# A change to a kernel

A Trainium2 kernel in raw Bass. Each change is traced through the code before it is run; then its result is given, and at the end why.

## The inputs

From the reference program:

~~~python
D_MODEL = 1024
BATCH = 1
SEQ = 512
DEPTH = 1
N_MIXERS = 4
N_SSD_LAYERS = (DEPTH + N_MIXERS - 1) // N_MIXERS
N_GLA_LAYERS = (DEPTH + N_MIXERS - 2) // N_MIXERS
N_RWKV_LAYERS = (DEPTH + N_MIXERS - 3) // N_MIXERS
N_S5_LAYERS = (DEPTH + N_MIXERS - 4) // N_MIXERS
DEEPNORM_ALPHA = (2 * DEPTH) ** 0.25
DEEPNORM_BETA = (8 * DEPTH) ** -0.25
LN_EPS = 1e-5
RMS_EPS = 1e-5
SSD_D_INNER = 2 * D_MODEL
SSD_HEAD_DIM = 64
SSD_N_HEADS = SSD_D_INNER // SSD_HEAD_DIM
SSD_N_GROUPS = 4
SSD_D_STATE = 128
SSD_CONV = 4
SSD_CHUNK = 64
SSD_CONV_DIM = SSD_D_INNER + 2 * SSD_N_GROUPS * SSD_D_STATE
SSD_IN_DIM = SSD_D_INNER + SSD_CONV_DIM + SSD_N_HEADS
GLA_N_HEADS = 4
GLA_D_K = D_MODEL // 2
GLA_D_V = D_MODEL
GLA_GATE_RANK = 16
GLA_TAU = 16.0
GLA_CHUNK = 64
GLA_IN_DIM = 2 * GLA_D_K + 2 * GLA_D_V + GLA_GATE_RANK
RWKV_HEAD_DIM = 64
RWKV_N_HEADS = D_MODEL // RWKV_HEAD_DIM
RWKV_DECAY_LORA = 64
RWKV_A_LORA = 64
RWKV_GATE_LORA = 160
RWKV_GN_EPS = 64e-5
TOP_K = 2
~~~

The reference program's inputs, by name, type and shape:

~~~text
x: float32 [1, 512, 1024]
c: float32 [1, 1024]
ada_w: float32 [1, 1024, 6144]
ada_b: float32 [1, 6144]
ln1_g: float32 [1, 1024]
ln1_b: float32 [1, 1024]
ln2_g: float32 [1, 1024]
ln2_b: float32 [1, 1024]
ssd_w_in: float32 [1, 1024, 5152]
ssd_conv_w: float32 [1, 4, 3072]
ssd_conv_b: float32 [1, 3072]
ssd_dt_bias: float32 [1, 32]
ssd_a_log: float32 [1, 32]
ssd_d: float32 [1, 32]
ssd_norm_g: float32 [1, 2048]
ssd_w_out: float32 [1, 2048, 1024]
gla_w_in: float32 [0, 1024, 3088]
gla_w_gate: float32 [0, 16, 512]
gla_b_gate: float32 [0, 512]
gla_norm_g: float32 [0, 1024]
gla_w_out: float32 [0, 1024, 1024]
rwkv_mu: float32 [0, 6, 1024]
rwkv_w_in: float32 [0, 3, 1024, 1024]
rwkv_w0: float32 [0, 1024]
rwkv_w_w1: float32 [0, 1024, 64]
rwkv_w_w2: float32 [0, 64, 1024]
rwkv_a0: float32 [0, 1024]
rwkv_w_a1: float32 [0, 1024, 64]
rwkv_w_a2: float32 [0, 64, 1024]
rwkv_w_g1: float32 [0, 1024, 160]
rwkv_w_g2: float32 [0, 160, 1024]
rwkv_k_k: float32 [0, 1024]
rwkv_k_a: float32 [0, 1024]
rwkv_r_k: float32 [0, 16, 64]
rwkv_gn_g: float32 [0, 1024]
rwkv_gn_b: float32 [0, 1024]
rwkv_w_out: float32 [0, 1024, 1024]
s5_w_in: float32 [0, 1024, 1024]
s5_a_re: float32 [0, 64, 64]
s5_a_im: float32 [0, 64, 64]
s5_log_dt: float32 [0, 64]
s5_b_re: float32 [0, 64, 64, 16]
s5_b_im: float32 [0, 64, 64, 16]
s5_c_re: float32 [0, 64, 16, 64]
s5_c_im: float32 [0, 64, 16, 64]
s5_d: float32 [0, 1024]
s5_w_glu: float32 [0, 1024, 2048]
s5_w_out: float32 [0, 1024, 1024]
moe_w_up: float32 [1, 16, 1024, 2048]
moe_w_down: float32 [1, 16, 1024, 1024]
router_w: float32 [1024, 16]
router_b: float32 [16]
~~~

## The kernel

This version passes the check below. Parts that the changes do not touch are left out, as marked.

~~~python
from contextlib import ExitStack
import numpy as np
import concourse.bass as bass
from concourse import mybir
F32 = mybir.dt.float32
F32R = mybir.dt.float32r
I32 = mybir.dt.int32
ALU = mybir.AluOpType
ACT = mybir.ActivationFunctionType
AX = mybir.AxisListType
ds = bass.ds
P = 128
D = 1024
T = 512
DC = D // P
TT = T // P
# ... lines 17 to 36 left out
AHEAD = 8
ROWS = 2 * T
BLOCKS = ROUNDS * E
def build(nc, x, c, ada_w, ada_b, ln1_g, ln1_b, ln2_g, ln2_b, w_in, conv_w, conv_b, dt_bias, a_log,
          d_skip, norm_g, w_out, w_up, w_down, router_w, router_b, out):
    ctx = ExitStack()
    with ctx:
# ... lines 44 to 60 left out
        before = place(P)
# ... lines 62 to 99 left out
        place = space(half, "raw", 2 * DC * D, F32)
        raw = place(2 * DC * D).rearrange("p (i n) -> p i n", i=DC)
# ... lines 102 to 165 left out
        hid = place(D)
        sgate = place(D)
        ylast = sgate
        pieces += [hid, sgate]
        ring_at = place.top[0]
        xt = place(TT * D).rearrange("p (t n) -> p t n", t=TT)
        lnr = place(2 * D).rearrange("p (a n) -> p a n", a=2)
        ring = [place(2 * D, at) for at in (ring_at + 10 * D, ring_at + 12 * D, ring_at, ring_at + 2 * D, ring_at + 6 * D, ring_at + 8 * D)]
        place.top[0] = ring_at + 14 * D
        lnr2 = ring[0].rearrange("p (a n) -> p a n", a=2)
        x1 = oacc
        h2f = [oacc[:, t, :] for t in range(TT)]
        xg = place(D)
        yblk = place(D)
        first = [lnr[:, 0, :], lnr[:, 1, :], ring[4][:, 0:D], ring[5][:, 0:D]]
        second = [xg, hid, ring[4][:, D:], ring[5][:, D:]]
        extra = place(4 * P).rearrange("p (t s) -> p t s", t=TT)
        xfull = yblk.rearrange("p (k s) -> p k s", k=DC)
        rb = place(E)
        nbf = place(2)
        tokl = place(2)
        tokt = place(2 * TT).rearrange("p (e t) -> p e t", e=2)
        r3 = lambda w, n=E: place(w * n).rearrange("p (t e) -> p t e", e=n)
        prob, mask, wts, pm = r3(TT), r3(TT), r3(TT), r3(TT)
        tab = place(TT * (BLOCKS + 2) * 5).rearrange("p (t b c) -> p t b c", t=TT, c=5)
        wslot = place(BLOCKS + 2)
        m0 = [mod_at]
        def r4(w, n=E):
            m0[0] += w * n
            return both(w * n, m0[0] - w * n)
        selp, rank, tie, order = (r4(TT).rearrange("p (t e) -> p t e", e=E) for _ in range(4))
        gsum, grank = (r4(TT, EG).rearrange("p (t e) -> p t e", e=EG) for _ in range(2))
        pairs = [r4(TT * EG).rearrange("p (n e j) -> p n e j", e=4, j=4) for _ in range(2)]
        red, red2, cnt = r4(TT, 1), r4(TT, 1), r4(1)
        cum = r4(TT + 1).rearrange("p (t e) -> p t e", e=E)
        place = space(half, "moe_r", 21200, F32R)
# ... lines 202 to 207 stand in the diff
        whi = place(TT * E).rearrange("p (t e) -> p t e", t=TT)
        place = space(half, "moe_i", 2 * (BLOCKS + 2) + 2, I32)
        idx = place(2 * (BLOCKS + 2)).rearrange("p (b c) -> p b c", c=2)
        gix = place(1)
        six = place(1)
        half.close()
        ps = ctx.enter_context(nc.psum_tensor("ps", [P, 8, 512], F32))
        bank = lambda i: ps[:, i, :]
        bank4 = lambda i: ps[:, i, :].rearrange("p (c t) -> p c t", c=4)
        def sems(names):
            return [sem(n) for n in names.split()]
        ld_c, ld_small, ld_x, ld_wdt, ld_bg, ld_ln, ld_r, ld_out = sems("ld_c ld_small ld_x ld_wdt ld_bg ld_ln ld_r ld_out")
        s_const, s_cact, s_adaA, s_modp, s_rowp, s_rowc = sems("s_const s_cact s_adaA s_modp s_rowp s_rowc")
        s_xtp, s_hraw, s_hinh, s_hinl, s_hinv = sems("s_xtp s_hraw s_hinh s_hinl s_hinv")
        s_dth, s_dtl, s_dtp, s_dtv, s_pre, s_prea = sems("s_dth s_dtl s_dtp s_dtv s_pre s_prea")
        s_tokp, s_tok, s_el = sems("s_tokp s_tok s_el")
        s_uh, s_ul, s_unit = sems("s_uh s_ul s_unit")
        s_cv0, s_tap, s_cv, s_silu, s_gtap, s_zc, s_zs = sems("s_cv0 s_tap s_cv s_silu s_gtap s_zc s_zs")
        s_cb, s_cbm, s_btr, s_btok, s_xtr, s_xdt, s_xw, s_gc = sems("s_cb s_cbm s_btr s_btok s_xtr s_xdt s_xw s_gc")
        s_st, s_stu, s_stm = sems("s_st s_stu s_stm")
        s_abc, s_seg, s_dec, s_e, s_m, s_ch = sems("s_abc s_seg s_dec s_e s_m s_ch")
        s_y, s_y1, s_yz, s_sq, s_sqs, s_ms = sems("s_y s_y1 s_yz s_sq s_sqs s_ms")
        s_var, s_sqrt, s_rs, s_yh, s_yl = sems("s_var s_sqrt s_rs s_yh s_yl")
        s_out, s_oacc, s_adau, s_bc, s_bcu = sems("s_out s_oacc s_adau s_bc s_bcu")
        s_adap, s_modt, s_rwp, s_rws, s_rwc, s_wo, s_prex, s_xfa, s_xfd, s_diag = sems("s_adap s_modt s_rwp s_rws s_rwc s_wo s_prex s_xfa s_xfd s_diag")
        s_n, s_fold, s_var1, s_sd1, s_shift, s_nrm, s_sum, s_lasth, s_lastl, s_row, s_done = sems("s_n s_fold s_var1 s_sd1 s_shift s_nrm s_sum s_lasth s_lastl s_row s_done")
        ld_zero, s_first, s_h2f, s_x1p, s_pool = sems("ld_zero s_first s_h2f s_x1p s_pool")
        s_h2t, s_h2tc, s_lg, s_mx, s_ex, s_mask, s_pos, s_nblk = sems("s_h2t s_h2tc s_lg s_mx s_ex s_mask s_pos s_nblk")
        s_wh, s_wl, s_wu = sems("s_wh s_wl s_wu")
        s_tab, s_tabc, s_sel, s_idxp, s_idx, s_gix, s_six, s_ready = sems("s_tab s_tabc s_sel s_idxp s_idx s_gix s_six s_ready")
        s_gate0, ld_h2, ld_g, ld_sc = sems("s_gate0 ld_h2 ld_g ld_sc")
        s_xgt, s_xeh, s_xel, s_gate, s_hid, s_hp, s_hTh, s_hTl, s_ye = sems("s_xgt s_xeh s_xel s_gate s_hid s_hp s_hTh s_hTl s_ye")
        ld_adaA = [sem(f"ld_adaA{i}") for i in range(DC)]
        ld_ada = [sem(f"ld_ada{i}") for i in range(2)]
        ld_u = [sem(f"ld_u{i}") for i in range(2)]
        ld_y = [sem(f"ld_y{i}") for i in range(TT)]
        ld_w = [sem(f"ld_w{i}") for i in range(RING)]
        ld_raw = [sem(f"ld_raw{i}") for i in range(2)]
        x_bank = lambda k: 1 + k % 6
        mod_bank = lambda p: (0, 7)[p % 2]
        column_half = lambda a, n: a.rearrange("p (a h n) -> p a h n", a=2, h=2)[:, :, n, :]
        fold_bank = (0, 4, 1, 0)
        x_ld = ld_u + ld_y
        x_tile_bank = lambda g, i: (0, 1, 2, 6, 7, 1)[i] if isinstance(g, int) and g == 0 else i % 2
        wo_bank = lambda i: (0, 1, 4)[i % 3]
        out_bank = lambda t: (6, 7, 2, 3)[t]
        turn_bank = lambda h: 6 + h % 2
        x_banks = (0, 6, 7, 1)
        row_bank = (2, 4, 6, 0)
        ctx.enter_context(nc.allow_non_contiguous_dma("columns of a few constants"))
        block = ctx.enter_context(nc.Block())
        def groups(run, body, last):
            with run.Fori(0, G - 1) as g:
                body(g)
# ... lines 262 to 267 stand in the diff
            return TU * g + (XU + i)
        def unit_x(g, i):
            return i if isinstance(g, int) and g == 0 else TU * g + (i - TU + XU + ZU)
        def unit_o(g, q, last):
            return TU * g + (XU + ZU + (0 if last else XU) + q)
        def moe_unit(b, i, first=False):
            return AHEAD + i if first else MU * b + (AHEAD + i - 4)
        part_slot = lambda i: (i + 2) % PARTS
        def moe_loads(b, i):
            return 16 * (MU // RING) * b + 16 * (i // RING)
        @block.sync
        def _(sp):
            sp.dma_start(ccol, c.rearrange("a (p k) -> p (a k)", k=DC)).then_inc(ld_c, 16)
            adaA_v = ada_w.rearrange("l (p k) n -> p (l k) n", k=DC)
            for k in range(DC):
                if k == DC - 1:
                    for t in range(TT):
                        sp.dma_start(oacc[:, t, :], x[0, t * P:(t + 1) * P, :]).then_inc(ld_x, 16)
                if k < DC - 1:
                    sp.dma_start(adaA[k], adaA_v[:, k, 0:2 * D]).then_inc(ld_adaA[k], 16)
                else:
                    for n in range(2):
                        sp.dma_start(column_half(adaA[k], n), column_half(adaA_v[:, k, 0:2 * D], n)).then_inc((ld_adaA[k], ld_ada[1])[n], 16)
            w_v = w_in.rearrange("l (k p) n -> p (l k) n", p=P)
            def load_tile(u, slot, col):
                sp.wait_ge(s_ul, u - 1)
                sp.dma_start(stage[:, slot, :].rearrange("p (k n) -> p k n", k=DC), w_v[:, :, ds(col, P)]).then_inc(ld_u[slot], 16)
            x_col = lambda g, i: g * NS + (COL_B, COL_C)[i] if i < XBC else g * GW + (COL_X + (i - XBC) * P)
            def load_x(g, i):
                load_tile(unit_x(g, i), i % 2, x_col(g, i))
            for i in range(NT):
                sp.dma_start(x_stage[i].rearrange("p (k n) -> p k n", k=DC), w_v[:, :, x_col(0, i):x_col(0, i) + P]).then_inc(x_ld[i], 16)
            wo_v = w_out.rearrange("l (g k p) n -> p (l g) k n", p=P, k=4)
            def ada_piece(g, k):
                sp.wait_ge(s_adau, DC * g + max(k, 1))
                sp.dma_start(ada[:, k % 2, :], adaA_v[:, k, ds(g * D + 2 * D, D)]).then_inc(ld_ada[k % 2], 16)
# ... lines 304 to 340 left out
                for i, row in enumerate((ln1_g, ln1_b)):
                    sp.dma_start(lnr[:, i, :], row[0:1, :].broadcast_to([P, D])).then_inc(ld_ln, 16)
                for k in range(3, DC - 2):
                    mod_piece(k)
            def turn(g):
                load_z = lambda i: load_tile(unit_z(g, i), i % 2, g * GW + i * P)
                load_z(0)
                load_z(1)
                load_bias(g)
                ada_piece(g, 0)
                ada_piece(g, 1)
                load_z(2)
                load_z(3)
                def load_o(q):
                    sp.wait_ge(s_ul, unit_o(g, q, False) - 1)
                    n, kk = q // 2, q % 2
                    sp.dma_start(stage[:, q % 2, :].rearrange("p (k n) -> p k n", k=2),
                                 wo_v[:, ds(g, 1), 2 * kk:2 * kk + 2, n * 512:(n + 1) * 512].rearrange("p a k n -> p (a k) n")).then_inc(ld_u[q % 2], 16)
                for i in range(NT):
                    load_x(g + 1, i)
                load_o(0)
                ada_piece(g, 2)
                load_o(1)
                ada_piece(g, 3)
                load_o(2)
                ada_piece(g, 4)
                ada_piece(g, 5)
                load_o(3)
                ada_piece(g, 6)
                ada_piece(g, 7)
            groups(sp, turn, lambda g: last_turn())
            up_v = w_up.rearrange("l e (k p) n -> (l e) p k n", p=P)
            dn_v = w_down.rearrange("l e (k p) n -> (l e) p k n", p=P)
            def load_up(e, i):
                sp.dma_start(ring[i % RING], up_v[ds(e, 1), :, i, :].rearrange("a p n -> p (a n)")).then_inc(ld_w[i % RING], 16)
            def load_down(e, j, last=False):
# ... lines 377 to 384 stand in the diff
            sp.wait_ge(s_adap, 3)
            for i in range(4):
                load_raw(i)
            sp.wait_ge(s_wo, TT)
            load_up(1, 4)
            load_up(1, 5)
            sp.wait_ge(s_wo, 2 * TT)
            mod_piece(DC - 2)
            mod_piece(DC - 1)
            load_up(1, 6)
            load_up(1, 7)
            sp.wait_ge(s_lg, 2 * TT)
            sp.wait_ge(s_rws, 5)
            sp.wait_ge(s_adap, DC - 1)
            for i in range(4, DC):
                load_raw(i)
            for t in range(TT):
# ... lines 402 to 409 stand in the diff
                for i in range(DC if isinstance(b, int) else RING, MU):
                    if isinstance(b, int) and i == DC:
                        sp.wait_ge(s_x1p, 2 * TT)
                    sp.wait_ge(s_wl, moe_unit(b, i) - RING + 1)
                    if i < DC:
                        load_up(up_e, i)
                    else:
                        load_down(dn_e, i - DC)
            def load_next(b, up_n):
                for i in range(RING):
                    sp.wait_ge(s_wl, moe_unit(b, MU + i) - RING + 1)
                    load_up(up_n, i)
            load_rest(1, 1, 0)
            load_next(1, 2)
            with sp.Fori(2, final) as b:
                load_rest(b, sp.snap(b % E), sp.snap((b + (E - 1)) % E))
                load_next(b, sp.snap((b + 1) % E))
            load_rest(final, E - 1, E - 2)
            for j in range(4):
                sp.wait_ge(s_wl, moe_unit(final, MU + j) - RING + 1)
                load_down(E - 1, j, True)
            sp.wait_ge(s_xgt, 2 * final + 2)
            sp.wait_ge(s_first, 1)
            for t in range(TT):
                if t == 1:
                    sp.wait_ge(s_hp, 2 * final + 4)
                elif t == 2:
                    sp.wait_ge(s_wl, moe_unit(final, MU))
                sp.dma_start(first[t], ydram[t * P:(t + 1) * P, :]).then_inc(ld_y[t], 16)
                sp.dma_start(second[t], ydram[T + t * P:T + (t + 1) * P, :]).then_inc(ld_y[t], 16)
                if t == 2:
                    sp.wait_ge(s_wl, moe_unit(final, MU + 1))
                    for i, row in enumerate((ln2_g, ln2_b)):
                        sp.dma_start(lnr2[:, i, :], row[0:1, :].broadcast_to([P, D])).then_inc(ld_ln, 16)
            for t in range(TT - 1):
                sp.wait_ge(s_sum, 2 * TT + t + 1)
# ... lines 446 to 451 left out
        def _(pool):
# ... lines 453 to 476 left out
            def unit_low(u, slot, to=None):
                to = wsplit[:, slot] if to is None else to
                pool.wait_ge(s_uh, u + 1)
                pool.tensor_tensor(to[:, 1, :], stage[:, slot, :], to[:, 0, :].bitcast(F32), ALU.subtract).then_inc(s_ul, 1)
            def open_low(i):
                pool.wait_ge(s_uh, i + 1)
                pool.tensor_tensor(open_part(i, 1), x_stage[i], open_part(i, 0).bitcast(F32), ALU.subtract).then_inc(s_ul, 1)
            pool.wait_ge(s_dth, 1)
            pool.tensor_tensor(dtsplit[1], wdt, dtsplit[0].bitcast(F32), ALU.subtract).then_inc(s_dtl, 1)
            open_low(0)
            for k in range(POOL_LOWS):
                pool.wait_ge(s_hinh, k + 1)
                pool.tensor_tensor(hin[:, 1, k, :], hraw[:, k % 4, :], hin[:, 0, k, :].bitcast(F32), ALU.subtract).then_inc(s_hinl, 1)
# ... lines 490 to 539 left out
                                        bounds_check=ROWS - 1, oob_is_err=False).then_inc(ld_sc, 16)
            pool.wait_ge(ld_zero, 32)
            pool.wait_ge(s_xgt, 2)
            select(1)
            pool.wait_ge(ld_h2, 16 * TT)
            gather(1)
            select(2)
            select(3)
            pool.wait_ge(s_tab, 2)
            pool.wait_ge(s_nblk, 1)
            final = pool.value_load(nblk_i[0:1, 1:2], min_val=E - 1, max_val=BLOCKS - 1)
            def turn(b):
                gather(b + 1)
                select(b + 3)
                scatter(b - 1, yblk)
            turn(1)
            with pool.Fori(2, final) as b:
                turn(b)
            def back_rows(e):
                for t in range(TT):
                    op = pool.tensor_scalar((sel, extra)[e][:, t, :], iota, tokt[:, e, t:t + 1], None, ALU.is_equal)
                op.then_inc(s_sel, 1)
            pool.wait_ge(s_idxp, final + 2)
            pool.tensor_copy(tokl, idx[:, ds(final - 1, 2), 0]).then_inc(s_pool, 1)
            pool.wait_ge(s_pool, 2)
            for t in range(TT):
                op = pool.tensor_scalar(tokt[:, :, t], tokl, float(-P * t), None, ALU.add)
            op.then_inc(s_pool, 1)
            pool.wait_ge(s_pool, 3)
            pool.wait_ge(s_sel, final + 3)
            pool.sem_inc(s_ready, 1)
            back_rows(0)
            back_rows(1)
            pool.wait_ge(s_x1p, 2 * TT)
            pool.wait_ge(ld_sc, 16 * final)
            pool.sem_inc(s_first, 1)
            pool.wait_ge(s_wl, moe_unit(final + 1, 0) + 1)
            pool.sem_inc(s_ready, 1)
            for t in range(TT):
                pool.wait_ge(ld_y[t], 48)
                pool.tensor_tensor(x1[:, t, :], x1[:, t, :], first[t], ALU.add).then_inc(s_sum, 1)
                pool.wait_ge(s_sum, 2 * t + 1)
                pool.tensor_tensor(x1[:, t, :], x1[:, t, :], second[t], ALU.add).then_inc(s_sum, 1)
            for t in range(TT - 1):
                pool.wait_ge(s_nrm, TT + t + 1)
                pool.tensor_tensor(first[t], first[t], lnr2[:, 1, :], ALU.add).then_inc(s_sum, 1)
        @block.scalar
        def _(act):
            act.sem_inc(s_e, 1)
            act.dma_start(rows[0:96, 0, :], conv_w.rearrange("a k (j p) -> (a k j) p", p=P)).then_inc(ld_small, 16)
            act.dma_start(rows[96:120, 0, :], conv_b.rearrange("a (j p) -> (a j) p", p=P)).then_inc(ld_small, 16)
            act.dma_start(rows[0:16, 1, :], norm_g.rearrange("a (j p) -> (a j) p", p=P)).then_inc(ld_small, 16)
            act.dma_start(rows[16:24, 1, :], ln1_g.rearrange("a (j p) -> (a j) p", p=P)).then_inc(ld_small, 16)
            act.dma_start(rows[24:32, 1, :], ln1_b.rearrange("a (j p) -> (a j) p", p=P)).then_inc(ld_small, 16)
            act.dma_start(rows[32:48, 1, :], ada_b[:, 0:2 * D].rearrange("a (j p) -> (a j) p", p=P)).then_inc(ld_small, 16)
            act.dma_start(dsrow[0:2, :], d_skip.rearrange("a (j two) -> two (a j)", two=2)).then_inc(ld_small, 16)
            act.dma_start(dtb[0:32, :], dt_bias.rearrange("a h -> h a")).then_inc(ld_small, 16)
            act.dma_start(aneg[0:32, :], a_log.rearrange("a h -> h a")).then_inc(ld_small, 16)
            act.dma_start(wdt, w_in.rearrange("l (k p) n -> p (l k) n", p=P)[:, :, COL_DT:COL_DT + 32]).then_inc(ld_wdt, 16)
            act.wait_ge(ld_c, 16)
            act.activation(cact, ccol, ACT.Silu).then_inc(s_cact, 1)
            def unit_high(u, slot, nth):
                act.wait_ge(ld_u[slot], 16 * nth)
                act.wait_ge(s_unit, u - 1)
                act.activation(wsplit[:, slot, 0, :], stage[:, slot, :], ACT.Identity).then_inc(s_uh, 1)
            def open_high(i):
                act.wait_ge(x_ld[i], 16)
                if i >= 3:
                    act.wait_ge(s_unit, i - 2)
                act.activation(open_part(i, 0), x_stage[i], ACT.Identity).then_inc(s_uh, 1)
            act.wait_ge(ld_wdt, 16)
            act.activation(dtsplit[0], wdt, ACT.Identity).then_inc(s_dth, 1)
            open_high(0)
            for k in range(DC):
                act.wait_ge(s_hraw, k + 1)
                act.activation(hin[:, 0, k, :], hraw[:, k % 4, :], ACT.Identity).then_inc(s_hinh, 1)
            open_high(1)
            open_high(2)
            def turn_unit(g, i):
                unit_high(TU * g + (XU + i), i % 2, TU // 2 * g + (2 + i // 2))
            def conv0(g, i):
# ... lines 621 to 625 left out
                act.activation(conv[:, i % 2, :], bank(x_tile_bank(g, i)), ACT.Identity, bias=gtaps[:, 4, i:i + 1],
# ... lines 627 to 631 left out
            def zcopy(g, i):
                act.wait_ge(s_unit, unit_z(g, i) + 1)
                act.activation(yT[:, i, :], bank(i % 2), ACT.Identity).then_inc(s_zc, 1)
# ... lines 635 to 645 left out
            def y_high(g, q):
                act.activation(ysplit[:, 0, q, :], yT[:, q, :], ACT.Identity, scale=gnd[:, 0, q:q + 1]).then_inc(s_yh, 1)
            def turn(g, last):
                turn_unit(g, 1)
                act.wait_ge(s_btr, g + 1)
                act.activation(btok, bank4(5), ACT.Identity).then_inc(s_btok, 1)
# ... lines 652 to 698 left out
                if last:
                    act.wait_ge(s_abc, HG * G)
                    for i in (6, 7):
                        act.wait_ge(ld_u[i % 2], 16 * (TU // 2 * g + (2 + i // 2)))
                        act.activation(wlate[i - 6][:, 0, :], stage[:, i % 2, :], ACT.Identity).then_inc(s_uh, 1)
# ... lines 704 to 714 left out
            act.activation(dtv[0][0:32], ps[0:32, 3, :], ACT.Identity, bias=dtb[0:32]).then_inc(s_prea, 1)
# ... lines 716 to 729 left out
            act.activation(ysplit[0:32, 0, 1, :], stk[0:32], ACT.Identity).then_inc(s_prea, 1)
# ... lines 731 to 738 left out
            for g in range(G):
                act.activation(acg[0:64, g, :], ysplit[0:64, 0, 1, :].bitcast(F32), ACT.Identity, scale=gmask[0:64, g:g + 1]).then_inc(s_prea, 1)
# ... lines 741 to 753 left out
            def half_rows(h):
# ... lines 755 to 757 left out
                act.activation(preT[h % 4], bank4(turn_bank(h)), ACT.Identity).then_inc(s_h2tc, 1)
# ... lines 759 to 761 left out
            def fold_diagonals():
# ... lines 763 to 765 left out
                for a, col in enumerate((rowa, rowb)):
                    for k in range(DC):
                        op = act.activation(diag[a][:, k, :], ident, ACT.Identity, scale=col[:, k:k + 1])
                    op.then_inc(s_diag, 1)
            def fold_copy(i):
                act.wait_ge(s_rws, 2 + i)
                n = i % 2
                act.activation(modr[:, 2 - i // 2, n * 512:(n + 1) * 512], bank(fold_bank[i]), ACT.Identity).then_inc(s_fold, 1)
            def normalise(t):
                act.wait_ge(s_shift, t + 1)
                act.wait_ge(s_h2t, TT + t + 1)
                act.activation(xt[:, t, :], xt[:, t, :], ACT.Identity, bias=shift[:, t:t + 1], scale=rstd[:, t:t + 1]).then_inc(s_nrm, 1)
            def high(b, i):
                act.wait_ge(ld_w[i % RING], moe_loads(b, i))
                if isinstance(b, int) and b == 1 and i < DC:
                    act.wait_ge(s_wu, AHEAD + (6, 8, 10, 12)[i - 4])
                else:
                    act.wait_ge(s_wu, moe_unit(b, i) - PARTS + 1)
                act.activation(wr[:, part_slot(i), 0, :], ring[i % RING], ACT.Identity).then_inc(s_wh, 1)
            act.sem_inc(s_wh, AHEAD + DC + 4)
            act.sem_inc(s_hTh, 2)
            act.sem_inc(s_xeh, 2)
            fold_diagonals()
            for h in range(TT + 1):
                half_rows(h)
            deviation(0)
            normalise(0)
            half_rows(TT + 1)
            deviation(1)
            normalise(1)
            half_rows(TT + 2)
            deviation(2)
            fold_copy(0)
            half_rows(TT + 3)
            deviation(3)
            fold_copy(1)
            def rows_high(n, j):
                act.wait_ge(s_xgt, 2 * n + j + 1)
                act.activation(xe[:, 0, 4 * j:4 * j + 4, :], bank4(4 + j), ACT.Identity).then_inc(s_xeh, 1)
            def hidden_high(n, j, to):
                act.wait_ge(s_hp, 2 * n + j + 3)
                act.activation(to[:, 0, 4 * j:4 * j + 4, :], bank4(4 + j), ACT.Identity).then_inc(s_hTh, 1)
            def gates(b):
                if isinstance(b, int) and b == 0:
                    act.wait_ge(s_gate0, 1)
                else:
                    act.wait_ge(s_wu, moe_unit(b, DC))
# ... lines 813 to 818 stand in the diff
                act.activation(extra, bank4(4), ACT.Identity).then_inc(s_xeh, 1)
                rows_high(1, 1)
            def moe(b, last):
                for i in range(5 if isinstance(b, int) else 3, 6):
                    high(b, i)
                hidden_high(b - 1, 0, hT)
                hidden_high(b - 1, 1, hT)
                high(b, 6)
                high(b, 7)
                for i in range(DC, MU - 1):
                    high(b, i)
                gates(b)
                if not last:
                    rows_high(b + 1, 0)
                    rows_high(b + 1, 1)
                high(b, MU - 1)
                if last:
                    hidden_high(b, 0, xe)
                    hidden_high(b, 1, xe)
                for i in range(3):
                    high(b + 1, i)
            act.wait_ge(s_mx, 1)
            act.activation(prob, prob, ACT.Exp).then_inc(s_ex, 1)
            normalise(2)
            normalise(3)
            fold_copy(2)
            fold_copy(3)
            act.wait_ge(s_nrm, TT)
            act.activation(rstd, rstd, ACT.Silu)
            act.wait_ge(s_xgt, 1)
            for k in range(4):
                op = act.activation(xfull[:, k, :], ps[:, 4, k * P:(k + 1) * P], ACT.Identity, bias=rowb[:, k:k + 1], scale=rowa[:, k:k + 1])
            op.then_inc(s_xfa, 1)
            act.wait_ge(s_fold, 4)
            act.activation(lnr, lnr, ACT.Identity, scale=ALPHA).then_inc(s_fold, 1)
            moe_first()
# ... lines 855 to 862 left out
            act.wait_ge(s_wu, moe_unit(final + 1, 1))
            act.activation(rows2[:, 0, :], yblk, ACT.Identity).then_inc(s_lasth, 1)
            for t in range(TT):
                act.wait_ge(s_var1, TT + t + 1)
                act.activation(rstd[:, t:t + 1], mv[:, t, 1:2], ACT.Sqrt, bias=epsc).then_inc(s_sd1, 1)
                if t < TT - 1:
                    act.wait_ge(s_shift, TT + t + 1)
                    act.activation(first[t], first[t], ACT.Identity, scale=rstd[:, t:t + 1]).then_inc(s_nrm, 1)
        @block.vector
        def _(dve):
# ... lines 873 to 910 left out
            def hin_low(k):
                dve.wait_ge(s_hinh, k + 1)
                dve.tensor_tensor(hin[:, 1, k, :], hraw[:, k % 4, :], hin[:, 0, k, :].bitcast(F32), ALU.subtract).then_inc(s_hinv, 1)
            for k in range(DC):
# ... lines 915 to 920 left out
                if k >= 4:
                    dve.wait_ge(s_hinl, k - 3)
                dve.tensor_scalar(hraw[:, k % 4, :], bank(x_bank(k)), modcol(k, 1), modcol(k, 0),
                                  ALU.mult, ALU.add).then_inc(s_hraw, 1)
            for k in range(POOL_LOWS, DC):
# ... lines 926 to 935 left out
            def seg_head(g, h):
# ... lines 937 to 939 left out
                for k in range(TT):
                    a = gtok[:, k, 0, h:h + 1]
                    op = dve.tensor_scalar(seg[:, h % 2, k, :], ps[:, 2 + h % 2, k * P:(k + 1) * P], a, a, ALU.min, ALU.subtract)
# ... lines 943 to 992 left out
            def residual(n, t):
                cols = slice(n * 512, (n + 1) * 512)
                i = n * TT + t
                o, to = oacc[:, t, cols], xt[:, t, cols]
# ... lines 997 to 999 left out
                link(dve.tensor_tensor(o, o, modr[:, 0, cols], ALU.mult))
# ... lines 1001 to 1016 left out
            def y_low(g, q):
                dve.wait_ge(s_yh, 4 * g + q + 1)
                dve.scalar_tensor_tensor(ysplit[:, 1, q, :], yT[:, q, :], gnd[:, 0, q:q + 1], ysplit[:, 0, q, :].bitcast(F32), ALU.mult, ALU.subtract).then_inc(s_yl, 1)
# ... lines 1020 to 1113 left out
            step(dve.tensor_tensor(cv, ev, cv, ALU.subtract))
# ... lines 1115 to 1130 left out
            step(dve.tensor_tensor(ev.rearrange("p (c t) -> p c t", t=P), acum3[:, :, P - 1:P].broadcast_to([32, TT, P]), acum3, ALU.subtract))
            dve.wait_ge(s_prea, 6)
            dve.tensor_tensor(ysplit[32:64, 0, 1, :], stk[0:32], ysplit[0:32, 0, 1, :].bitcast(F32), ALU.subtract).then_inc(s_dtv, 2)
# ... lines 1134 to 1149 left out
            def modulate(t):
                dve.wait_ge(s_nrm, t + 1)
                dve.wait_ge(s_fold, 4)
                link(dve.tensor_tensor(h2f[t], xt[:, t, :], modr[:, 2, :], ALU.mult))
                dve.tensor_tensor(h2f[t], h2f[t], modr[:, 1, :], ALU.add).then_inc(s_h2f, 1)
            def low(b, i):
                dve.wait_ge(s_wh, moe_unit(b, i) + 1)
                dve.tensor_tensor(wr[:, part_slot(i), 1, :], ring[i % RING], wr[:, part_slot(i), 0, :].bitcast(F32), ALU.subtract).then_inc(s_wl, 1)
            dve.sem_inc(s_wl, AHEAD + DC + 4)
# ... lines 1159 to 1174 left out
            dve.tensor_tensor(prob, prob, b3(red), ALU.subtract).then_inc(s_mx, 1)
# ... lines 1176 to 1225 left out
            dve.tensor_copy(tab[:, :, 0:E, 2], whi.bitcast(F32))
            link(dve.tensor_tensor(tab[:, :, 0:E, 3], wts, whi.bitcast(F32), ALU.subtract))
            dve.tensor_copy(tabc[:, :, 0:5], tab[:, :, 0, :]).then_inc(s_tabc, 1)
            def slots(n):
                dve.wait_ge(s_idxp, n + 1)
                b = 6 if isinstance(n, int) and n == 0 else 4
                dve.tensor_scalar(idx[:, ds(n, 1), :].rearrange("p a c -> p (a c)"), ps[:, b, 0:2], float(ROWS), None, ALU.add)
                dve.tensor_scalar(wslot[:, ds(n, 1)], ps[:, b, 2:3], ps[:, b, 3:4], None, ALU.add).then_inc(s_idx, 1)
            link(dve.tensor_reduce(nbf[:, 0:1], ps[:, 7, TT * E:TT * E + E], AX.X, ALU.max))
            link(dve.tensor_scalar(cnt[:, 0:1], nbf[:, 0:1], float(P), float(E), ALU.is_gt, ALU.mult))
            link(dve.tensor_scalar(cnt[:, 1:2], nbf[:, 0:1], float(2 * P), float(E), ALU.is_gt, ALU.mult))
            link(dve.tensor_scalar(cnt[:, 2:3], nbf[:, 0:1], float(3 * P), float(E), ALU.is_gt, ALU.mult))
            link(dve.tensor_reduce(nbf[:, 1:2], cnt[:, 0:3], AX.X, ALU.add))
            dve.tensor_scalar(nblk_i[0:1, 0:1], nbf[0:1, 1:2], float(E), None, ALU.add)
            dve.tensor_scalar(nblk_i[0:1, 1:2], nbf[0:1, 1:2], float(E - 1), None, ALU.add).then_inc(s_nblk, 1)
            for n in range(2):
                gate_row(G - 1, n, 2 + n)
            def rows_low(n, j):
                dve.wait_ge(s_xeh, 2 * n + j + 1)
                h = slice(4 * j, 4 * j + 4)
                dve.tensor_tensor(xe[:, 1, h, :], bank4(4 + j), xe[:, 0, h, :].bitcast(F32), ALU.subtract).then_inc(s_xel, 1)
            def hidden(b, j):
                half = slice(j * 512, (j + 1) * 512)
                dve.wait_ge(s_gate, 2 * b + j + 1)
                if isinstance(b, int) and b == 0:
                    dve.wait_ge(s_wu, AHEAD + DC)
                dve.tensor_tensor(hid[:, half], sgate[:, half], bank(2 + j), ALU.mult).then_inc(s_hid, 1)
            def hidden_low(n, j, to):
                dve.wait_ge(s_hTh, 2 * n + j + 3)
                h = slice(4 * j, 4 * j + 4)
                dve.tensor_tensor(to[:, 1, h, :], bank4(4 + j), to[:, 0, h, :].bitcast(F32), ALU.subtract).then_inc(s_hTl, 1)
            def evacuate(n, u, to, first_bank):
                dve.wait_ge(s_wu, u)
                two = lambda a: a.rearrange("p (n f) -> p n f", n=2)
                dve.scalar_tensor_tensor(two(to), ps[:, first_bank:first_bank + 2, :], wslot[:, ds(n, 1)], two(modr[:, 3, :]),
# ... lines 1261 to 1270 stand in the diff
                slots(2)
                low(1, 4)
                rows_low(1, 1)
                hidden(0, 0)
                hidden(0, 1)
            def moe(b, last):
                for i in range(5 if isinstance(b, int) else 3, 6):
                    low(b, i)
                hidden_low(b - 1, 0, hT)
                hidden_low(b - 1, 1, hT)
                low(b, 6)
                low(b, 7)
                low(b, DC)
                if not last:
                    slots(b + 2)
                low(b, DC + 1)
                low(b, DC + 2)
                hidden(b, 0)
                hidden(b, 1)
                if not last:
                    rows_low(b + 1, 0)
                    rows_low(b + 1, 1)
                low(b, MU - 1)
                if last:
                    hidden_low(b, 0, xe)
                    hidden_low(b, 1, xe)
                for i in range(3):
                    low(b + 1, i)
                dve.wait_ge(ld_sc, 16 * (b - 1) + 16)
                evacuate(b - 1, moe_unit(b, MU), yblk, 6)
            for t in range(TT):
                modulate(t)
            dve.wait_ge(s_xgt, 2)
            for k in range(4, DC):
                op = dve.tensor_scalar(xfull[:, k, :], ps[:, 5, (k - 4) * P:(k - 3) * P], rowa[:, k:k + 1], rowb[:, k:k + 1], ALU.mult, ALU.add)
            op.then_inc(s_xfd, 1)
# ... lines 1307 to 1321 left out
            dve.tensor_tensor(rows2[:, 1, :], yblk, rows2[:, 0, :].bitcast(F32), ALU.subtract).then_inc(s_lastl, 1)
            dve.wait_ge(s_wu, moe_unit(final + 1, 4))
# ... lines 1324 to 1333 left out
            def finish(t):
                dve.wait_ge(s_var1, TT + t + 1)
                dve.wait_ge(s_sum, 2 * t + 2)
                link(dve.scalar_tensor_tensor(two(first[t]), ps[:, row_bank[t]:row_bank[t] + 2, :], mv[:, t, 0:1], two(lnr2[:, 0, :]), ALU.subtract, ALU.mult))
                dve.wait_ge(s_sd1, TT + t + 1)
                dve.reciprocal(rstd[:, t:t + 1], rstd[:, t:t + 1]).then_inc(s_shift, 1)
                if t == TT - 1:
                    dve.wait_ge(s_shift, 2 * TT)
                    for n in range(2):
                        cols = slice(n * 512, (n + 1) * 512)
                        dve.scalar_tensor_tensor(first[t][:, cols], first[t][:, cols], rstd[:, t:t + 1], lnr2[:, 1, cols], ALU.mult, ALU.add).then_inc(s_done, 1)
# ... lines 1345 to 1351 left out
        def _(pe):
# ... lines 1353 to 1412 left out
            pe.wait_ge(s_dtl, 1)
# ... lines 1414 to 1418 left out
            for k in range(DC):
                if k < POOL_LOWS:
                    pe.wait_ge(s_hinl, k + 1)
                else:
                    pe.wait_ge(s_hinv, k - POOL_LOWS + 1)
# ... lines 1424 to 1520 left out
            def fold_row(i):
                if i == 3:
                    pe.wait_ge(s_fold, 1)
# ... lines 1524 to 1676 left out
                        d = 4 * j + k
                        op = nc.tensor.transpose(ps[:, 4 + j, k * P:(k + 1) * P], xg[:, d * P:(d + 1) * P], ident)
                    op.then_inc(s_xgt, 1)
            def turn_hidden(n):
                for j in range(2):
                    pe.wait_ge(s_hid, 2 * n + j + 3)
                    for k in range(4):
                        d = 4 * j + k
                        op = nc.tensor.transpose(ps[:, 4 + j, k * P:(k + 1) * P], hid[:, d * P:(d + 1) * P], ident)
                    op.then_inc(s_hp, 1)
            def products(to, xh, xl, wh, wl, start, stop):
                n = range(len(to))
                for i in n:
                    mm(to[i], xh, wh[i], start=start, stop=False)
                for i in n:
                    mm(to[i], xh, wl[i], start=False, stop=False)
                for i in n:
                    op = mm(to[i], xl, wh[i], start=False, stop=stop)
                return op
            def down(u, j, first_bank, rows):
                slot = part_slot(j)
                pe.wait_ge(s_wl, u + 1)
                for kk in range(2):
                    k = 2 * j + kk
                    cols = [[wr[:, slot, s, kk * D + n * 512:kk * D + (n + 1) * 512] for n in range(2)] for s in range(2)]
                    op = products([bank(first_bank), bank(first_bank + 1)], rows[:, 0, k, :], rows[:, 1, k, :], cols[0], cols[1], k == 0, k == DC - 1)
                op.then_inc(s_wu, 1)
            def raw_unit(i, banks, rows=None):
                x = xfull if rows is None else rows
                for n in banks:
                    op = mm(bank(n), x[:, i, :], raw[:, i, n * 512:(n + 1) * 512], start=(i == 0), stop=(rows is None and i == DC - 1))
                return op
            def moe_first():
                pe.wait_ge(s_xfa, 1)
                pe.wait_ge(ld_raw[0], 16 * 4)
                for i in range(4):
# ... lines 1713 to 1736 stand in the diff
                        pe.wait_ge(s_hid, 4)
                        raw_unit(i, range(2, 4), extra).then_inc(s_wu, 1)
                    else:
                        raw_unit(i, range(4), extra).then_inc(s_wu, 1)
                    if i == 1:
                        pe.wait_ge(s_xel, 4)
                        turn_hidden(0)
                for i in range(4, DC):
                    pe.wait_ge(s_wl, moe_unit(b, i) + 1)
                    cols = [[wr[:, part_slot(i), s, n * 512:(n + 1) * 512] for n in range(4)] for s in range(2)]
                    products([bank(n) for n in range(4)], xe[:, 0, i, :], xe[:, 1, i, :], cols[0], cols[1], False, i == DC - 1).then_inc(s_wu, 1)
                    if i == 4:
                        pe.wait_ge(s_hTl, 2)
                        slot_rows(3)
                turn_rows(2)
                pe.wait_ge(s_hTl, 2)
                pe.wait_ge(s_ye, 1)
                for j in range(4):
                    down(moe_unit(b, DC + j), j, 6, hT)
            def moe(b, last):
                for i in range(DC):
                    if i % 4 == 0:
                        pe.wait_ge(s_xel, 2 * b + i // 4 + 1)
                    pe.wait_ge(s_wl, moe_unit(b, i) + 1)
                    cols = [[wr[:, part_slot(i), s, n * 512:(n + 1) * 512] for n in range(4)] for s in range(2)]
                    x = [xe[:, s, i, :] for s in range(2)]
                    if i == 0:
                        pe.wait_ge(s_gate, 2 * b)
                        products([bank(n) for n in range(2)], x[0], x[1], cols[0][0:2], cols[1][0:2], True, False)
                        pe.wait_ge(s_hid, 2 * b + 2)
                        products([bank(n) for n in range(2, 4)], x[0], x[1], cols[0][2:4], cols[1][2:4], True, False).then_inc(s_wu, 1)
                    else:
                        products([bank(n) for n in range(4)], x[0], x[1], cols[0], cols[1], False, i == DC - 1).then_inc(s_wu, 1)
                    if i == 1:
                        pe.wait_ge(s_xel, 2 * b + 2)
                        turn_hidden(b - 1)
# ... lines 1773 to 1783 left out
            pe.sem_inc(s_wu, AHEAD)
# ... lines 1785 to 1796 left out
            pe.wait_ge(s_fold, 4)
# ... lines 1798 to 1811 left out
            for j in range(4):
                if j == 3:
                    rows_before(0)
                down(moe_unit(final + 1, j), j, 0, xe)
# ... lines 1816 to 1847 left out
~~~

## The check

Each version is built for the chip and then run in the instruction-level simulator with its race detector on. The run must end, and the outputs must be finite and agree with the reference within bounds. A version can fail by a data race, a semaphore race, a deadlock, NaN or inf, wrong values, a read of memory that it has not written, or a refusal by the build. The simulator fills memory that was never written with NaN and refuses most reads of bytes that still belong to an earlier tile. The race detector takes semaphore waits and drains, with what follows from them, as order. Queue order serves between TensorE's matmuls and transposes, except in the row-tile case below; on another engine it does not order a compute instruction's write after an earlier compute instruction's read, whatever the distance. It also counts as data races, when nothing orders them, two engines on one PSUM bank and 32-partition quadrant, reads included; two matmuls from different row tiles of one tiling mode into one bank and quadrant; and two Pool instructions in which different Q7 cores both read or both write the same 16 partitions, the cores being counted from each operand's start partition. A wait on an engine's compute instruction covers its earlier compute instructions. Most reads of SBUF or PSUM bytes last written under another tensor's name are refused, padding included.

## Change 1, to the kernel above

~~~diff
--- before.py
+++ after.py
@@ -202,6 +202,8 @@
         wr = place(PARTS * 4 * D).rearrange("p (u s n) -> p u s n", u=PARTS, s=2)
         xe = place(2 * DC * P).rearrange("p (s k t) -> p s k t", s=2, k=DC)
         hT = place(2 * DC * P).rearrange("p (s k t) -> p s k t", s=2, k=DC)
+        raw_part = lambda i: wr[:, i // 2, i % 2, :]
+        x0 = xe[:, :, 0:4, :]
         rows2 = wr[:, 2, 0, :].rearrange("p (s n) -> p s n", s=2)
         sel = place(TT * P).rearrange("p (t s) -> p t s", t=TT)
         tabc = place(TT * 6).rearrange("p (t c) -> p t c", t=TT)
@@ -262,6 +264,9 @@
             last(G - 1)
         ZU, XU, OU = ZT, NT, 4
         POOL_LOWS = 6
+        ld_raw1, LD_OPEN = x_ld[2:6], (16, 16, 16, 16)
+        s_x0h, s_x0l, DT_PARTS = s_dth, s_dtl, 1
+        s_rawh, s_rawl, HIN_HIGHS, HIN_LOWS = s_hinh, s_hinl, DC, POOL_LOWS
         TU = ZU + XU + OU
         assert XU % 2 == 0 and TU % 2 == 0 and ZU % 2 == 0
         def unit_z(g, i):
@@ -377,8 +382,8 @@
                 i = (0 if last else DC) + j
                 sp.dma_start(ring[i % RING].rearrange("p (k n) -> p k n", k=2),
                              dn_v[ds(e, 1), :, 2 * j:2 * j + 2, :].rearrange("a p k n -> p (a k) n")).then_inc(ld_w[i % RING], 16)
-            def load_raw(i, e=0):
-                sp.dma_start(raw[:, i, :], up_v[e, :, i, :]).then_inc(ld_raw[i // 4], 16)
+            def load_raw(i):
+                sp.dma_start(raw[:, i, :], up_v[0, :, i, :]).then_inc(ld_raw[i // 4], 16)
             for i in range(RING):
                 sp.sem_inc(ld_w[i], 16 if i >= 4 else 32)
             sp.wait_ge(s_yl, 4 * G + 1)
@@ -402,8 +407,8 @@
                 sp.wait_ge(s_h2f, t + 1)
                 sp.dma_start(h2d[t * P:(t + 1) * P, :], oacc[:, t, :]).then_inc(ld_h2, 16)
             for i in range(4):
-                sp.wait_ge(s_wu, AHEAD + i + 1)
-                load_raw(i, 1)
+                sp.wait_ge(s_wu, AHEAD + 4 + i + 1)
+                sp.dma_start(raw[:, i, :], up_v[1, :, i, :]).then_inc(ld_raw1[i], 16)
             sp.wait_ge(s_nblk, 1)
             final = sp.value_load(nblk_i[0:1, 1:2], min_val=E - 1, max_val=BLOCKS - 1)
             def load_rest(b, up_e, dn_e):
@@ -813,6 +818,12 @@
                 for j in range(2):
                     act.activation(sgate[:, j * 512:(j + 1) * 512], bank(j), ACT.Silu).then_inc(s_gate, 1)
             def moe_first():
+                act.wait_ge(s_xfd, 1)
+                act.activation(x0[:, 0], xfull[:, 4:DC, :], ACT.Identity).then_inc(s_x0h, 1)
+                act.wait_ge(ld_raw[1], 16 * 4)
+                for i in range(4, DC):
+                    act.wait_ge(s_wu, AHEAD + i - 4 + 1)
+                    act.activation(raw_part(i - 4), raw[:, i, :], ACT.Identity).then_inc(s_rawh, 1)
                 gates(0)
                 high(1, 4)
                 act.wait_ge(s_xgt, 2 + 1)
@@ -1261,10 +1272,15 @@
                                          ALU.mult, ALU.mult).then_inc(s_ye, 1)
             def moe_first():
                 slots(0)
-                slots(1)
-                dve.wait_ge(ld_h2, 16 * TT)
-                dve.wait_ge(s_fold, 4 + 1)
+                dve.wait_ge(s_x0h, DT_PARTS + 1)
+                dve.tensor_tensor(x0[:, 1], xfull[:, 4:DC, :], x0[:, 0].bitcast(F32), ALU.subtract).then_inc(s_x0l, 1)
                 for t in range(TT):
+                    dve.wait_ge(s_rawh, HIN_HIGHS + t + 1)
+                    dve.tensor_tensor(raw_part(4 + t), raw[:, 4 + t, :], raw_part(t).bitcast(F32), ALU.subtract).then_inc(s_rawl, 1)
+                    if t == 0:
+                        slots(1)
+                        dve.wait_ge(ld_h2, 16 * TT)
+                        dve.wait_ge(s_fold, 4 + 1)
                     dve.tensor_tensor(x1[:, t, :], xt[:, t, :], lnr[:, 0, :], ALU.mult).then_inc(s_x1p, 1)
                     dve.wait_ge(s_x1p, 2 * t + 1)
                     dve.tensor_tensor(x1[:, t, :], x1[:, t, :], lnr[:, 1, :], ALU.add).then_inc(s_x1p, 1)
@@ -1713,24 +1729,28 @@
                     raw_unit(i, range(4)).then_inc(s_wu, 1)
                     if i == 1:
                         slot_rows(1)
-                pe.wait_ge(s_xfd, 1)
-                pe.wait_ge(ld_raw[1], 16 * 4)
+                pe.wait_ge(s_x0l, DT_PARTS + 1)
+                def late_unit(i, banks):
+                    cols = [[raw_part(i - 4 * (1 - s))[:, n * 512:(n + 1) * 512] for n in banks] for s in range(2)]
+                    return products([bank(n) for n in banks], x0[:, 0, i - 4, :], x0[:, 1, i - 4, :], cols[0], cols[1], False, i == DC - 1)
                 for i in (4, 5):
-                    raw_unit(i, range(4)).then_inc(s_wu, 1)
-                    if i == 4:
+                    pe.wait_ge(s_rawl, HIN_LOWS + i - 3)
+                    late_unit(i, range(4)).then_inc(s_wu, 1)
+                for i in (6, 7):
+                    pe.wait_ge(s_rawl, HIN_LOWS + i - 3)
+                    op = late_unit(i, range(2))
+                    if i == 6:
                         pe.wait_ge(s_idx, 2)
                         slot_rows(2)
-                for i in (6, 7):
-                    op = raw_unit(i, range(2))
                 op.then_inc(s_gate0, 1)
                 turn_rows(1)
                 for i in (6, 7):
-                    raw_unit(i, range(2, 4)).then_inc(s_wu, 1)
+                    late_unit(i, range(2, 4)).then_inc(s_wu, 1)
             def moe_second():
                 b = 1
-                pe.wait_ge(ld_raw[0], 16 * 8)
                 pe.wait_ge(s_xeh, 3)
                 for i in range(4):
+                    pe.wait_ge(ld_raw1[i], LD_OPEN[i] + 16)
                     if i == 0:
                         pe.wait_ge(s_gate, 2)
                         raw_unit(i, range(2), extra)
~~~

### Trace

1. The diff, hunk by hunk.
- Names: `raw_part(i)` views `wr` slots 0-3 (F32R), and `x0` views `xe` k 0-3.
- Aliases: `ld_raw1 = x_ld[2:6]`, `s_x0h/s_x0l` on `s_dth/s_dtl`, `s_rawh/s_rawl` on `s_hinh/s_hinl`.
- `load_raw` loses its expert argument.
- SP: the expert 1 loads into `raw[:, 0..3]` wait 4 units longer and increment `ld_raw1[i]`.
- ACT `moe_first`: high parts of `xfull[:, 4:]` and `raw[:, 4..7]`.
- DVE `moe_first`: the low parts, with `slots(1)` and the x1 waits moved into t == 0.
- PE: units 4-7 become three-product units, `slot_rows(2)` moves to i == 6, and `moe_second` waits on `ld_raw1[i]`.

2. Shape and slots. `ring` has 6 entries. The F32R space is 21200 words. With PARTS = 4, `wr` takes 16384, `xe` and `hT` 2048 each, and `sel` 512, giving 20992. PARTS = 5 would not fit. `raw_part(0..7)` needs slots 0-3, so it fits. Both new names are views, so the space is unchanged. Highs of units 4..7 go to raw_part 0..3 (slots 0, 1) and lows to raw_part 4..7 (slots 2, 3). `late_unit` at i = 4 takes `raw_part(0)` for s = 0 and `raw_part(4)` for s = 1. At i = 7 it takes 3 and 7. The indices agree.

3. Does `high(1, 4)` overwrite a part still in use? `part_slot(4)` = 6 % 4 = 2, the lows of units 4 and 5. It waits for `AHEAD + 6`. Units 0-3 give +4 and late units 4 and 5 give +6, so slot 2 is free. `high(1, 5)` takes slot 3 at +8, after the second halves of 6 and 7. `high(1, 6)` takes slot 0 at +10 and `high(1, 7)` slot 1 at +12. `low` follows through `s_wh`. These are ordered.

4. Does anything rewrite `x0` too early? For n = 1, j = 0 the rows go to `extra`, and `rows_high(1, 1)` writes k 4-7. The first later write to k 0-3 is `rows_high(2, 0)`, waiting for `s_xgt` 5. `turn_rows(2)` on PE supplies that after all late units, and TensorE matmuls complete in program order. This closes.

5. Counts on the reused compute semaphores. `s_dth`: 1 from `dtsplit`, then 2 from x0, and DVE waits for 2. `s_dtl`: Pool 1, DVE 2, PE waits for 2. `s_hinh`: 8 from the `hin` loop, then 9..12, and DVE waits for `8 + t + 1`. `s_hinl`: 6 from Pool, then 7..10. PE waits for `6 + i - 3`, which is 7, 8, 9, 10. The old waits (`s_dth` 1, `s_hinh` up to 8, `s_hinl` up to 6) precede the mixer work that leads to `s_xgt` and `s_xfd`, so the new increments come after them. The counts match in the printed lines.

6. Could the new order deadlock? ACT's raw high for i = 4 needs `AHEAD + 1` and for i = 7 needs +4. PE's F32 units supply those without needing the new parts. DVE `slots(0)` and `slots(1)` need rows that PE issues before the late units. `ld_h2` is reached once SP has sent its four rows, and `s_fold` 5 is incremented before ACT's `moe_first`. PE at i == 6 needs `s_idx` 2, which DVE gives at t == 0. SP's loads wait for +5 .. +8, all reached before `moe_second`. No cycle is seen.

7. New operands. ACT and DVE read `raw[:, 4..7]` from SBUF. ACT waits for `ld_raw[1]` at 64, and DVE inherits that through `s_rawh`. Outputs are F32R in SBUF, with equal sizes (2048 columns, or 4 x 128). `xfull` k 4-7 is written by DVE and covered for ACT by `s_xfd`. Who held the bytes of `moe_r` before is in left-out lines, so nothing is claimed there.

8. `raw[:, i]` for expert 1: SP waits for `AHEAD + 4 + i + 1`, stricter than unit i's own `AHEAD + i + 1`. PE waits for `LD_OPEN[i] + 16` = 32 on `ld_raw1[i]`. Since `x_ld = ld_u + ld_y`, `x_ld[2:6]` is `ld_y[0..3]`. The opening x tiles 2..5 gave each 16 through `then_inc(x_ld[i], 16)`, consumed by `open_high`. The new load makes 32. The wait is exact.

9. Who else counts on `ld_y`? At the end SP issues `first[t]` and `second[t]`, each `.then_inc(ld_y[t], 16)`. Pool then runs `pool.wait_ge(ld_y[t], 48)`. Before the change the total was 16 + 16 + 16 = 48, so the wait covered both rows. Now, for t = 0, it is 16 (opening) + 16 (expert 1 raw) = 32 before the two row loads, and 64 after them. The diff has no hunk at that wait. The value 48 is therefore reached when either row load has landed, or through a mix of engine increments from both. The same holds for t = 1, 2, 3.

10. Does another printed wait hide this? `s_wl >= moe_unit(final + 1, 0) + 1` orders Pool after work on weights, not after the `ydram` loads. `s_sum` orders only Pool's own additions. Pool reads `first[t]` and then `second[t]` with only 48 of 64 guaranteed. The Trainium skill's DMA page warns of this case: with two DMAs in flight on one semaphore, early engine completions of one fill the other's count, and only the full count means the data has landed. Two DMAs on one queue need not complete in order either. So the wait can be met by different increments, and the reads of both rows are unordered with the DMA writes.

11. Weighing. The splitting, the slots and the reused compute counts hold as printed. The stale 48 on `ld_y[t]` is certain on every schedule. It is both an ambiguous wait and, behind it, a data race on `first[t]`/`second[t]`. The wait comes before the reads, so the forecast is a semaphore race, with a data race as the near alternative.

Verdict before the run: it fails with a semaphore race (chance of passing: 4 in 100).

### Result

The version failed with a semaphore race.

~~~text
SemaphoreRace: Pool (I-984) waits for semaphore $241 ld_y0 >= 48, which can be met by SP (I-547) (incremented it to 48) and also by SP (I-548) (incremented it to 64): on hardware the wait may pass after either.
~~~

## Trying a fix

Steps 9 and 10 found this fault: Pool's `ld_y0 >= 48` can be met by SP I-547 or I-548, the two row loads that lift the count to 48 and 64. The wait must ask for the full 64, on all four `ld_y[t]`.

~~~diff
--- before.py
+++ after.py
@@ -582,5 +582,5 @@
             pool.sem_inc(s_ready, 1)
             for t in range(TT):
-                pool.wait_ge(ld_y[t], 48)
+                pool.wait_ge(ld_y[t], 64)
                 pool.tensor_tensor(x1[:, t, :], x1[:, t, :], first[t], ALU.add).then_inc(s_sum, 1)
                 pool.wait_ge(s_sum, 2 * t + 1)
~~~

Each `ld_y[t]` receives four increments of 16: opening tile, expert 1 row block, `first[t]` and `second[t]`. At 64 both row loads have landed before Pool reads, and no later printed increment exists. No space or order changes, and no deadlock arises because all four loads are always issued. The remaining risk is a second fault that the race hid, such as an earlier user of the `wr` or `xe` bytes in left-out lines. Chance of passing: 90 in 100.

The patched version passed the check.

The run confirms that 64 on the four `ld_y[t]` waits removes the semaphore race and that no other fault of the change shows under this check; the patched version was not run on a chip. The patch cures the fault: Pool now waits for both row loads. It gives up no part of the change, and no overlap that was sound.

## Why change 1 failed

The rule is in the Trainium skill's DMA page: two DMAs in flight on one semaphore can fill each other's count, and only the full count means that the data has landed. Before the change the wait asked for the full total, which protected both reads.

A chip would be exposed too: one row block, or parts of both, may still be in flight, so Pool could add stale bytes into `x1`.

The trace in hindsight. Steps 8 to 10 decided it, and recounted they hold. So do the compute counts 2, 9 to 12 and 7 to 10, the unit thresholds +5 to +8 and the sum 20992 of the four tiles that step 2 lists; `tabc` (24 words) and `whi` stand in the same space and are not in that sum.

Step 2 inferred PARTS = 4 from the space, since its definition is not printed. Steps 5 and 7 rested partly on left-out lines, the latter leaving the earlier owner of the bytes open. The patched version differs only in the 64, so its pass under this check settles the doubts on slots, reused counts, deadlock and operands there. The data race named behind the wait was not reported; the 64 removes it.

To carry over. When a change adds increments to an existing semaphore, directly or through an alias or slice, resolve the name and recount every later wait on that semaphore, in all engine blocks, including those the diff does not touch.
